# A change to a kernel

A Trainium2 kernel in raw Bass. Each change is traced through the code before it is run; then its result is given, and at the end why.

## The inputs

From the reference program:

~~~python
D_MODEL = 1024
BATCH = 1
SEQ = 1024
DEPTH = 1
MIX_WIDTH = D_MODEL
GDN_WIDTH = MIX_WIDTH // 2
GDN_HEAD_DIM = 64
GDN_HEADS = GDN_WIDTH // GDN_HEAD_DIM
GDN_CHUNK = 64
CONV_K = 5
SGU_WIDTH = MIX_WIDTH - GDN_WIDTH
SGU_GROUPS = 4
SGU_GROUP_DIM = SGU_WIDTH // SGU_GROUPS
SGU_CHUNK = 128
FF_DIM = 4 * D_MODEL
EPS = 1e-6
SPLIT_SIZES = (GDN_WIDTH, GDN_WIDTH, GDN_WIDTH, GDN_WIDTH,
               GDN_HEADS, GDN_HEADS, GDN_HEADS, GDN_HEADS,
               SGU_WIDTH, SGU_WIDTH)
SPLIT_POINTS = tuple(int(s) for s in np.cumsum(SPLIT_SIZES)[:-1])
IN_COLS = sum(SPLIT_SIZES)
_first_inputs = first_inputs
_narrow_inputs = first_inputs
CHUNK = 64
SSM_WIDTH = D_MODEL // 2
SSM_GROUP = 16
SSM_GROUPS = SSM_WIDTH // SSM_GROUP
SSM_STATE = 64
CONV_WIDTH = D_MODEL // 2
CONV_K_2 = 3
FFN_HIDDEN = ((8 * D_MODEL // 3 + 255) // 256) * 256
IN_COLS_2 = SSM_WIDTH + 3 * CONV_WIDTH + 2 * D_MODEL
ALPHA = (2.0 * DEPTH) ** 0.25
BETA = (8.0 * DEPTH) ** -0.25
def setup_inputs(seed=0):
    out = dict(first_inputs(seed))
    for name, value in second_inputs(seed + 1).items():
        if name != "x":
            out[name + "_2"] = value
    return out
def setup_inputs(seed=0):
    import zlib
    import numpy as np
    out = dict(_drawn_inputs(seed))
    spreads = {}
    factors = {'glu_b_2': 2.921}
    for name, (base, spread) in spreads.items():
        noise = np.random.default_rng([zlib.crc32(name.encode()), seed]).standard_normal(out[name].shape)
        drawn = base * np.exp(spread * noise) if base else spread * noise
        out[name] = __import__('jax').numpy.asarray(drawn.astype(out[name].dtype))
    for name, factor in factors.items():
        out[name] = (out[name] * factor).astype(out[name].dtype)
    return out
~~~

## The kernel

This version passes the check below. Parts that the changes do not touch are left out, as marked.

~~~python
from contextlib import ExitStack
import numpy as np
import concourse.bass as bass
from concourse import mybir
F32 = mybir.dt.float32
F32R = mybir.dt.float32r
ALU = mybir.AluOpType
ACT = mybir.ActivationFunctionType
AX_X = mybir.AxisListType.X
P = 128
SEQ = 1024
D = 1024
NT = SEQ // P
KT = D // P
BANKS = 8
HEADS, HD = 8, 64
GW = HEADS * HD
# ... lines 18 to 38 left out
ROUNDER = 12582912.0
LEVELS = 7
MASKS = 2 * LEVELS + 4
def shape_constants():
    i = np.arange(P)[:, None]
    j = np.arange(P)[None, :]
    out = np.zeros((P, MASKS, P), np.float32)
    for lv in range(LEVELS):
        b = 1 << lv
        low = (i // (2 * b) == j // (2 * b)) & ((i // b) % 2 == 1) & ((j // b) % 2 == 0)
        out[:, lv] = low
        out[:, LEVELS + lv] = low.T
    out[:, 2 * LEVELS] = i <= j
    out[:, 2 * LEVELS + 1] = i >= j
    out[:, 2 * LEVELS + 2] = i == j
    out[:, 2 * LEVELS + 3] = 1.0
    return out
G_NORM1 = 0
G_QKV = G_NORM1 + 16
G_ROWS = G_QKV + 48
G_SGU = G_ROWS + 17
G_Z = G_SGU + 8
G_SGT = G_Z + 8
G_GDN = G_SGT + 8
def gdn_order():
    both, batches = (0, 1), [(d, h) for d in (0, 1) for h in (0, 1)]
    order = [("sums", d) for d in both] + [("rows", *x) for x in batches]
# ... lines 66 to 74 stand in the diff
GDN_AT = gdn_order()
GDN_ROUND = len(GDN_AT)
assert GDN_ROUND % BANKS == 0
G_MIXT = G_GDN + NT * GDN_ROUND
G_WOUT = G_MIXT + 8
G_NORM2 = G_WOUT + 16
G_FF = G_NORM2 + 16
FF_ROUND = 24
FF_ROUNDS = FF // 512
G_NORM3 = G_FF + FF_ROUNDS * FF_ROUND
G_U = G_NORM3 + 16
G_SSM = G_U + 8
SSM_STEP = 12
SSM_ROUND = 2 * SSM_STEP
S_HC, S_WT, S_KALL, S_UT, S_W, S_Y = 0, 2, 4, 5, 6, 8
G_YT = G_SSM + SSM_ROUNDS * SSM_STEP
G_GLU = G_YT + 8
G_B = G_GLU + 8
G_MRG = G_B + 8
MRG_ROUND = 16
MRG_ROUNDS = 4
G_WO = G_MRG + MRG_ROUNDS * MRG_ROUND
G_LN1 = G_WO + 16
G_F2 = G_LN1 + 16
F2_ROUND = 24
def build(nc, A, out, consts):
    with ExitStack() as ctx:
# ... lines 102 to 106 left out
        ps = ctx.enter_context(nc.psum_tensor("ps", [P, BANKS, 512], F32))
        def area(at, *shape, parts=P):
            size = int(np.prod(shape))
            assert at + size <= WORDS
            v = sb[0:parts, at:at + size]
            if len(shape) == 2:
                v = v.rearrange("p (a b) -> p a b", b=shape[1])
            elif len(shape) == 3:
                v = v.rearrange("p (a b c) -> p a b c", b=shape[1], c=shape[2])
            return v
# ... lines 117 to 122 left out
        AT_X, AT_H, AT_W, AT_WORK, AT_CONST = 0, 8192, 16384, 24576, 46336
        X = area(AT_X, NT, D)
        H = area(AT_H, KT, SEQ)
# ... lines 126 to 128 left out
        ident, ones = masks[:, 2 * LEVELS + 2, :], masks[:, 2 * LEVELS + 3, :]
# ... lines 130 to 141 left out
        conv_taps = area(at + 4, 12, CONV_K)
        gdn_gain = area(at + 64, HD)
        dt_row = area(at + 128, 16)
        alog_row = area(at + 144, 16)
        rs_arg, rs_root, rs_y, rs_t = (area(at + 160 + 128 * n, 128) for n in range(4))
        assert at + 672 <= WORDS
        QKV = area(AT_WORK, NT, 3 * GW)
        Z = area(AT_X, NT, GW)
        SU = area(AT_X + 4096, NT, GW)
        SV = area(AT_WORK + 12288, NT, GW)
        O = SV
        TMP = AT_WORK + 16384
        raw = [area(TMP + 1028 * b, 1028) for b in range(2)]
        cv = [area(TMP + 2056 + 1024 * b, SEQ) for b in range(2)]
        GT = TMP + 4104
        wgate = area(GT, KT, 32)
        graw = area(GT + 256, NT, 32)
        gdec = area(GT + 512, NT, 16)
        gbeta = area(GT + 640, NT, 16)
        gt1 = area(GT + 768, NT, 16)
        gt2 = area(GT + 896, NT, 16)
        assert GT + 1024 <= AT_CONST
        sgu_w = area(TMP, SG, P)
        sq = area(TMP + 512, 1024)
        vst = area(TMP + 1536, 16)
        Lm, Tm, Um, Cm = ([area(AT_W + 1024 * (2 * n + d), HEADS, P) for d in range(2)] for n in range(4))
# ... lines 168 to 178 stand in the diff
        exin = [area(gd + 1024 + 64 * d, 3, HEADS) for d in range(2)]
        ex = [area(gd + 1152 + 64 * d, 3, HEADS) for d in range(2)]
        bege = [area(gd + 1280 + 64 * d, HEADS) for d in range(2)]
        egl = [area(gd + 1408 + 64 * d, 4) for d in range(2)]
        gnow = [area(gd + 1536 + 64 * d, HEADS) for d in range(2)]
        def batch(x, h):
            return x[:, h:HEADS:2]
        def half(x, head):
            lo = HD * (head % 2)
            return x[lo:lo + HD, head // 2, :]
        def level_columns(x, lv, d):
            width = 1 << lv
            return x.rearrange("p k (n a b) -> p k n a b", a=2, b=width)[:, :, :, d, :]
        mixT = H
        xin = area(AT_WORK, NT, D)
        Hs = [split_area(f"H_{n}", AT_H + 8192 * q, KT, SEQ) for q, n in enumerate(("hi", "lo"))]
        ffs = [split_area(f"ff_{n}", AT_WORK + 4096 * q, 4, SEQ) for q, n in enumerate(("hi", "lo"))]
        ws = [[split_area(f"w{b}_{n}", AT_WORK + 8192 + 4096 * b + 2048 * q, 2048) for q, n in enumerate(("hi", "lo"))]
              for b in range(2)]
        wraw = [plain_area(f"wraw{b}", AT_WORK + 16384 + 2048 * b, 2048) for b in range(2)]
        fft = [plain_area(f"fft{b}", AT_WORK + 20480 + 512 * b, 512) for b in range(2)]
        xn = area(AT_WORK + 8192, NT, D)
        BZ = area(AT_WORK, WT, SEQ)
        U = area(AT_WORK + 4096, NT, W2)
        YA = area(AT_WORK + 4096, WT, SEQ)
        M = area(AT_WORK + 8192, KT, SEQ)
# ... lines 205 to 213 left out
        hids = [split_area(f"hid_{n}", AT_WORK + 2048 * q, 2, SEQ) for q, n in enumerate(("hi", "lo"))]
        ws2 = [[split_area(f"v{b}_{n}", AT_WORK + 4096 + 4096 * b + 2048 * q, 2048) for q, n in enumerate(("hi", "lo"))]
# ... lines 216 to 218 left out
        assert AT_WORK + 16384 + 6144 + 1024 <= AT_CONST + 2 * LEVELS * P
# ... lines 220 to 233 left out
        assert at2 + 576 <= AT_CONST + 2 * LEVELS * P
# ... lines 235 to 284 left out
        full = [sem(f"full{b}") for b in range(BANKS)]
        drained = [sem(f"drained{b}") for b in range(BANKS)]
# ... lines 287 to 313 left out
        gdn_vk = sem("gdn_vk")
# ... lines 315 to 339 left out
        def wait_full(eng, start, k, i=None, per=0):
            b, use = where(start, k, i, per)
            eng.wait_ge(full[b], use + 1)
            return b
        def wait_drained(eng, start, k, i=None, per=0):
            b, use = where(start, k, i, per)
            eng.wait_ge(drained[b], use + 1)
# ... lines 347 to 371 left out
        Z0 = 3 * GW
        SU0 = 4 * GW + 4 * HEADS
        slab_cols = [0, 512, 1024, SU0 + GW, SU0, Z0]
# ... lines 375 to 381 left out
        def _(sp):
# ... lines 383 to 396 left out
            sp.dma_start(wgate, w_in[:, 4 * GW:4 * GW + 32].rearrange("(k p) n -> p k n", p=P)).then_inc(wgate_in, 16)
# ... lines 398 to 461 left out
            def ssm_moves(i, last):
                for r in range(2):
# ... lines 464 to 469 left out
                    for lag in range(SUB):
                        rows = slice(SSM_C * lag, SSM_C * (lag + 1))
# ... lines 472 to 526 left out
        def _(pe):
            def turn(dst, src):
                return nc.tensor.transpose(dst, src, ident)
            def rows_to_features(start, src):
                for j in range(NT):
                    pe.wait_ge(norm_rows, norm_base[0] + j + 1)
                    for h in range(2):
# ... lines 534 to 537 left out
                        mm.then_inc(full[b], 1)
# ... lines 539 to 546 left out
            def feature_tile(slot, ft, start, k0, kts=KT, src=H):
                for h in range(2):
# ... lines 549 to 552 left out
                    mm.then_inc(full[b], 1)
            for ct in range(13):
# ... lines 555 to 559 left out
                if ct >= 1:
                    pe.wait_ge(silu_done, ct)
                    for h in range(2):
# ... lines 563 to 566 left out
                        mm.then_inc(full[b], 1)
            def row_tiles(slot, start, k0, kts=KT, src=H):
                for t in range(NT):
# ... lines 570 to 573 left out
                    mm.then_inc(full[b], 1)
# ... lines 575 to 583 left out
            mm.then_inc(full[b], 1)
            pe.wait_ge(sguw_in, 16)
            for t in range(NT):
# ... lines 587 to 591 left out
                mm.then_inc(full[b], 1)
            pe.wait_ge(slab_in[1], 16 * 3)
            row_tiles(1, G_Z, 0)
            for t in range(NT):
# ... lines 596 to 599 left out
                mm.then_inc(full[b], 1)
            pe.wait_ge(gdn_ready, 1)
            with pe.Fori(0, NT) as i:
                both, batches = range(2), [(d, h) for d in range(2) for h in range(2)]
                def bank(*key):
                    return wait_bank(pe, G_GDN, GDN_AT[key], i, GDN_ROUND)
                def ready(*key):
                    wait_drained(pe, G_GDN, GDN_AT[key], i, GDN_ROUND)
                def four(key, h, lhs, rhs, width=P):
                    b = bank(*key)
                    for q in range(4):
                        mm = nc.tensor.matmul(ps[:, b, q * width:(q + 1) * width], lhs(2 * q + h), rhs(2 * q + h),
                                              start=True, stop=True)
                    mm.then_inc(full[b], 1)
                for d in both:
                    tile = i if d == 0 else i * -1 + 7
                    b = bank("sums", d)
                    gt = gdec[:, bass.ds(tile, 1), 8 * d:8 * d + 8]
                    nc.tensor.matmul(ps[:, b, 0:8], masks[:, 2 * LEVELS + d, :], gt, start=True, stop=True)
                    nc.tensor.matmul(ps[:, b, 8:16], ones, gt, start=True, stop=True).then_inc(full[b], 1)
                for d, h in batches:
                    pe.wait_ge(gdn_go, i * 2 + d + 1)
                    four(("rows", d, h), h, lambda x: gnow[d][:, x:x + 1].broadcast_to([P, P]),
                         lambda x: masks[:, 2 * LEVELS + d, :])
                for n, name in enumerate(("keys", "queries")):
                    for d in both:
                        pe.wait_ge(gdn_stage, i * 2 + d + 1)
                        b = bank(name, d)
                        for q in range(4):
                            at = 8 * n + 2 * q
                            mm = turn(ps[:, b, q * P:(q + 1) * P], KQ[d][:, at:at + 2, :])
                        mm.then_inc(full[b], 1)
                for name, source, rhs in (("kk", "keys", KTr), ("kq", "queries", QTr)):
                    for d, h in batches:
                        ready(source, d)
                        four((name, d, h), h, lambda x: half(KTr[d], x), lambda x: half(rhs[d], x))
                for d, h in batches:
                    pe.wait_ge(gdn_t0, i * 4 + 2 * d + h + 1)
                    b = bank("U", 0, d, h)
                    for q in range(4):
                        mm = turn(ps[:, b, q * P:(q + 1) * P], Tm[d][:, 2 * q + h, :])
                    mm.then_inc(full[b], 1)
                for lv in range(1, LEVELS):
                    for d, h in batches:
# ... lines 644 to 649 stand in the diff
                        four(("T", lv, d, h), h, lambda x: Qt[d][:, x, :], lambda x: cols[:, x, :, :], HD)
                    for d, h in batches:
                        ready("T", lv, d, h)
                        b = bank("U", lv, d, h)
# ... lines 654 to 676 stand in the diff
                        nc.tensor.matmul(ps[:, b, q * HD:(q + 1) * HD], half(QdT[d], x), half(S[d], x),
                                         start=True, stop=False)
                        mm = nc.tensor.matmul(ps[:, b, q * HD:(q + 1) * HD], DTm[d][:, x, :], vnew[d][:, x, :],
                                              start=False, stop=True)
                    mm.then_inc(full[b], 1)
                for d in both:
                    b = bank("kv", d)
                    for x in range(HEADS):
                        lo = HD * (x % 2)
                        mm = nc.tensor.matmul(ps[lo:lo + HD, b, (x // 2) * HD:(x // 2 + 1) * HD], Kdec[d][:, x, :],
                                              vnew[d][:, x, :], start=True, stop=True)
                    mm.then_inc(full[b], 1)
            for t in range(NT):
                pe.wait_ge(mix_rows, t + 1)
                b = wait_bank(pe, G_MIXT, t)
                for q in range(4):
                    mm = turn(ps[:, b, q * P:(q + 1) * P], O[:, t, q * P:(q + 1) * P])
                mm.then_inc(full[b], 1)
            for t in range(NT):
                wait_drained(pe, G_MIXT, t)
            for n in range(2):
                pe.wait_ge(slab_in[n], 16 * 4)
                row_tiles(n, G_WOUT, 8 * n, src=mixT)
            rows_to_features(G_NORM2, xn)
            for k in range(8, 16):
                wait_drained(pe, G_NORM2, k)
# ... lines 703 to 708 left out
            def ff_round(i, last):
                start, at = at_round(G_FF, i, FF_ROUND)
                for ft in range(4):
# ... lines 712 to 714 left out
                    for h in range(2):
                        b = wait_bank(pe, start, 2 * ft + h, **at)
                        cols = slice((ft % 2) * P, (ft % 2) * P + P)
                        split_product(ps[:, b, :], lambda a, k: wv[a][:, k, cols],
                                      lambda a, k: Hs[a][:, k, h * 512:h * 512 + 512], KT).then_inc(full[b], 1)
                for k in range(8):
                    wait_drained(pe, start, k, **at)
                for h in range(2):
                    pe.wait_ge(w_lo, i * 4 + 2 + h + 1)
                    wv = [w.ap().rearrange("p (k n) -> p k n", n=512) for w in ws[h]]
                    for t in range(NT):
                        b = wait_bank(pe, start, 8 + 8 * h + t, **at)
                        split_product(ps[:, b, :], lambda a, k: ffs[a][:, k, t * P:(t + 1) * P],
                                      lambda a, k: wv[a][:, k, :], 4).then_inc(full[b], 1)
# ... lines 729 to 732 left out
            def product(start, k0, out_ap, terms, i=None, per=0):
# ... lines 734 to 736 left out
                mm.then_inc(full[b], 1)
# ... lines 738 to 740 left out
            def ssm_step(i, r):
                def bank(k):
                    return wait_bank(pe, G_SSM, SSM_STEP * r + k, i, SSM_ROUND)
                def ready(k):
                    wait_drained(pe, G_SSM, SSM_STEP * r + k, i, SSM_ROUND)
                pe.wait_ge(hc_in[r], i * 16 + 16)
                for h in range(2):
                    b = bank(S_HC + h)
# ... lines 749 to 751 left out
                    mm.then_inc(full[b], 1)
                pe.wait_ge(ssm_w, i * 2 + r + 1)
                for n, src in enumerate((wt_re, wt_im)):
                    b = bank(S_WT + n)
# ... lines 756 to 758 left out
                    mm.then_inc(full[b], 1)
                b = bank(S_KALL)
# ... lines 761 to 765 left out
                mm.then_inc(full[b], 1)
                pe.wait_ge(ssm_u, i * 2 + r + 1)
                b = bank(S_UT)
                for g in range(GE):
                    mm = turn(ps[:, b, g * P:(g + 1) * P], Uq[:, g, :])
                mm.then_inc(full[b], 1)
                for n, wl in enumerate((wl_re, wl_im)):
                    ready(S_WT + n)
                    ready(S_UT)
                    b = bank(S_W + n)
# ... lines 776 to 778 left out
                    mm.then_inc(full[b], 1)
                pe.wait_ge(toep_in, i * (32 * SUB) + (16 * SUB * (r + 1) + 16))
                pe.wait_ge(ssm_state, i * 2 + r + 1)
                for g in range(GE):
                    b = bank(S_Y + g)
# ... lines 784 to 787 left out
                    mm.then_inc(full[b], 1)
# ... lines 789 to 793 left out
            for j in range(NT):
                b = wait_bank(pe, G_YT, j)
                for q in range(4):
                    mm = turn(ps[:, b, q * P:(q + 1) * P], U[:, j, q * P:(q + 1) * P])
                mm.then_inc(full[b], 1)
# ... lines 799 to 812 left out
            with pe.Fori(0, MRG_ROUNDS) as i:
                pe.wait_ge(slab_in[1], i * 32 + 16 * 7)
                pe.wait_ge(slab_in[0], i * 32 + 16 * 8)
                for ft in range(2):
                    for h in range(2):
                        hc = slice(512 * h, 512 * h + 512)
                        k0 = 4 * (2 * ft + h)
                        ca = slice(ft * P, ft * P + P)
                        cb = slice(256 + ft * P, 256 + ft * P + P)
                        for n, (slot, cols, src, kts) in enumerate(((1, ca, H, 8), (1, cb, H, 8),
                                                                    (0, ca, YA, 4), (0, cb, BZ, 4))):
                            product(G_MRG, k0 + n, lambda b: ps[:, b, :],
                                    [(ring[slot][:, k, cols], src[:, k, hc]) for k in range(kts)], i, MRG_ROUND)
# ... lines 826 to 831 left out
            def ln_rows_to_features(start):
                for j in range(NT):
                    pe.wait_ge(ln_rows, j + 1)
                    for h in range(2):
# ... lines 836 to 839 left out
                        mm.then_inc(full[b], 1)
# ... lines 841 to 843 left out
            def f2_round(i, last):
                start, at = at_round(G_F2, i, F2_ROUND)
                for ft in range(2):
                    pe.wait_ge(v_lo, i * 3 + ft + 1)
                    wv = [w.ap().rearrange("p (k n) -> p k n", n=256) for w in ws2[ft]]
                    for h in range(2):
                        for n in range(2):
                            b = wait_bank(pe, start, 4 * ft + 2 * h + n, **at)
                            split_product(ps[:, b, :], lambda a, k: wv[a][:, k, P * n:P * n + P],
                                          lambda a, k: Hs[a][:, k, 512 * h:512 * h + 512], KT).then_inc(full[b], 1)
# ... lines 854 to 857 left out
                for t in range(NT):
                    for h in range(2):
                        b = wait_bank(pe, start, 8 + 2 * t + h, **at)
                        split_product(ps[:, b, :], lambda a, k: hids[a][:, k, t * P:(t + 1) * P],
                                      lambda a, k: wv[a][:, k, 512 * h:512 * h + 512], 2).then_inc(full[b], 1)
            rounds(pe, F2_ROUNDS, f2_round)
        @block.scalar
        def _(act):
# ... lines 866 to 881 left out
            def copy_features(start, dst_of):
                for j in range(NT):
                    for h in range(2):
                        b = wait_full(act, start, 2 * j + h)
                        nc.scalar.copy(dst_of(j, h), ps[:, b, :].rearrange("p (k c) -> p k c", c=P)
# ... lines 887 to 895 left out
            for ct in range(13):
                if ct < 12:
                    if ct >= 2:
                        act.wait_ge(conv_done, ct - 1)
                    for h in range(2):
                        b = wait_full(act, G_QKV, dense_at(ct) + h)
                        nc.scalar.copy(raw[ct % 2][:, 2 + 512 * h:514 + 512 * h], ps[:, b, :]).then_inc(drained[b], 1)
                if ct >= 1:
# ... lines 904 to 906 left out
                    for h in range(2):
                        b = wait_full(act, G_QKV, turn_at(c) + h)
                        nc.scalar.copy(QKV[:, 4 * h:4 * h + 4, c * P:(c + 1) * P],
# ... lines 910 to 925 left out
            for t in range(NT):
                b = wait_full(act, G_SGT, t)
                nc.scalar.copy(mixT[:, 4:8, :].rearrange("p k (j c) -> p k j c", j=8)[:, :, :, 16 * t:16 * t + 16],
                               ps[:, b, :].rearrange("p (k c j) -> p k j c", c=16, j=8)).then_inc(drained[b], 1)
            with act.Fori(0, NT) as i:
                both, batches = range(2), [(d, h) for d in range(2) for h in range(2)]
                def arrived(*key):
                    return wait_full(act, G_GDN, GDN_AT[key], i, GDN_ROUND)
                def drain(key, dst):
                    b = arrived(*key)
                    nc.scalar.copy(dst, ps[:, b, 0:dst.shape[1] * dst.shape[2]]
                                   .rearrange("p (k c) -> p k c", c=dst.shape[2])).then_inc(drained[b], 1)
                for d in both:
                    tile = i if d == 0 else i * -1 + 7
                    act.wait_ge(gdn_go, i * 2 + d + 1)
                    row = QKV[:, bass.ds(tile, 1), :]
                    nc.scalar.copy(KQ[d][:, 0:HEADS, :], row[:, :, GW:2 * GW].rearrange("p t (h e) -> p (t h) e", e=HD))
                    nc.scalar.copy(KQ[d][:, HEADS:, :], row[:, :, 0:GW].rearrange("p t (h e) -> p (t h) e", e=HD)
                                   ).then_inc(gdn_stage, 1)
                for d in both:
                    act.wait_ge(gdn_exin, i * 2 + d + 1)
                    nc.scalar.activation(ex[d], exin[d], ACT.Exp).then_inc(gdn_ex, 1)
                for d, h in batches:
                    b = arrived("rows", d, h)
                    lo = HD * h
                    nc.scalar.activation(QdT[d][lo:lo + HD], ps[lo:lo + HD, b, :].rearrange("p (k c) -> p k c", c=P),
                                         ACT.Exp).then_inc(gdn_rexp, 1)
                for name, dst in (("keys", KTr), ("queries", QTr)):
                    for d in both:
                        drain((name, d), dst[d])
                for d, h in batches:
                    act.wait_ge(gdn_din, i * 4 + 2 * d + h + 1)
                    nc.scalar.activation(batch(Cm[d], h), batch(Cm[d], h), ACT.Exp)
                    nc.scalar.activation(batch(DTm[d], h), batch(DTm[d], h), ACT.Exp).then_inc(gdn_dexp, 1)
                for d, h in batches:
# ... lines 961 to 975 stand in the diff
                nc.scalar.copy(mixT[:, 0:4, :].rearrange("p k (j c) -> p k j c", j=8)[:, :, :, 16 * t:16 * t + 16],
                               ps[:, b, :].rearrange("p (k c j) -> p k j c", c=16, j=8)).then_inc(drained[b], 1)
            def after_wout(j):
                wait_drained(act, G_WOUT, 8 + j)
            square_sums(X, after_wout)
            root(NT)
            def round_features(start, count):
                for j in range(NT):
                    for h in range(2):
                        b = wait_full(act, start, 2 * j + h)
                        nc.scalar.copy(Hs[0][:, 4 * h:4 * h + 4, j * P:(j + 1) * P],
                                       ps[:, b, :].rearrange("p (k c) -> p k c", c=P)).then_inc(feat_hi, 1)
            def round_slab(q, i):
                act.wait_ge(raw_in[q % 2], i * 32 + 16 * (q // 2 + 1))
                ff_slab_done(act, q - 2, i)
                nc.scalar.copy(ws[q % 2][0].ap(), wraw[q % 2]).then_inc(w_hi, 1)
            round_features(G_NORM2, 0)
            round_slab(0, 0)
            def ff_round(i, last):
                start, at = at_round(G_FF, i, FF_ROUND)
                for k in range(8):
                    b = wait_full(act, start, k, **at)
                    if isinstance(i, int) or k >= 2:
                        wait_drained(act, start, k - 2, **at)
                    else:
                        wait_drained(act, start - FF_ROUND, 6 + k, **at)
# ... lines 1002 to 1017 left out
            square_sums(X, after_ff, junk=area(AT_H, NT, D))
# ... lines 1019 to 1024 left out
            def ssm_step(i, r):
                n = i * 2 + r
                def drain(k, dst, parts, width):
                    b = wait_full(act, G_SSM, SSM_STEP * r + k, i, SSM_ROUND)
                    nc.scalar.copy(dst, ps[0:parts, b, 0:GE * width].rearrange("p (k c) -> p k c", c=width)
                                   ).then_inc(drained[b], 1)
# ... lines 1031 to 1038 left out
                drain(S_WT, wl_re, P, SSM_P)
                drain(S_WT + 1, wl_im, P, SSM_P)
                act.wait_ge(toep_in, i * (32 * SUB) + (16 * SUB * r + 16))
                drain(S_KALL, kall, SSM_C, P)
                drain(S_UT, uT, P, P)
            with act.Fori(0, SSM_ROUNDS // 2) as i:
                for h in range(2):
                    wait_drained(act, G_SSM - SSM_STEP, S_HC + h, i, SSM_ROUND)
                nc.scalar.copy(hc_bias[:, 0:1], bias_col[:, bass.ds(i, 1)])
                nc.scalar.copy(hc_bias[:, 1:2], bias_col[:, bass.ds(i + 4, 1)]).then_inc(hc_bias_set, 1)
# ... lines 1049 to 1061 left out
            with act.Fori(0, MRG_ROUNDS) as i:
                wait_drained(act, G_MRG - MRG_ROUND, 13, i, MRG_ROUND)
                nc.scalar.copy(bias_now[:, 0, :], bias_col[:, bass.ds(i * 2 + 12, 2)])
                nc.scalar.copy(bias_now[:, 1, :], bias_col[:, bass.ds(i * 2 + 20, 2)]).then_inc(bias_set, 1)
# ... lines 1066 to 1076 left out
            def layer_sums(waits, count):
                junk = area(AT_H, NT, D)
# ... lines 1079 to 1099 left out
            def round_slab2(q, i, waited=True):
                act.wait_ge(raw2_in[q], i * (32 if q < 2 else 16) + (32 if q < 2 else 16))
                nc.scalar.copy(ws2[q][0].ap(), wraw2[q]).then_inc(v_hi, 1)
            for q in range(3):
                round_slab2(q, 0)
            def f2_round(i, last):
                start, at = at_round(G_F2, i, F2_ROUND)
                for q in range(4):
# ... lines 1108 to 1114 left out
                    nc.scalar.copy(hids[0][:, q // 2, 512 * (q % 2):512 * (q % 2) + 512], hg[q % 2]).then_inc(hid_hi, 1)
# ... lines 1116 to 1127 left out
        def _(dve):
# ... lines 1129 to 1135 left out
            def inverse_root(n, factor=1.0):
# ... lines 1137 to 1141 left out
                then(V.tensor_tensor(t, y, y, ALU.mult))
                then(V.tensor_tensor(t, t, arg, ALU.mult))
                then(V.tensor_scalar(t, t, -0.5, 1.5, ALU.mult, ALU.add))
                then(V.tensor_tensor(y, y, t, ALU.mult))
            def rms_rows(src, dst, count):
                dve.wait_ge(gain_in, 16 * count)
                dve.wait_ge(norm_sums, count * NT)
                V.tensor_scalar(rs_arg[:, 0:NT], ssum, 1.0 / D, EPS, ALU.mult, ALU.add).then_inc(root_ask, 1)
                inverse_root(NT)
                for j in range(NT):
                    V.scalar_tensor_tensor(dst[:, j, :], src[:, j, :], rs_y[:, j:j + 1], gain,
                                           ALU.mult, ALU.mult).then_inc(norm_rows, 1)
# ... lines 1154 to 1160 left out
            for ct in range(12):
# ... lines 1162 to 1166 left out
                then(V.tensor_scalar(c, r[:, 0:SEQ], conv_taps[:, ct, 0:1], None, ALU.mult))
                for k in range(1, CONV_K):
                    ins = V.scalar_tensor_tensor(c, r[:, k:k + SEQ], conv_taps[:, ct, k:k + 1], c, ALU.mult, ALU.add)
# ... lines 1170 to 1177 left out
            for t in range(NT):
                qk = QKV[:, t, 0:2 * GW].rearrange("p (h e) -> p h e", e=HD)
                then(V.tensor_tensor(s3, qk, qk, ALU.mult))
# ... lines 1181 to 1185 left out
            then(V.tensor_scalar(y3[:, :, 0:8], y3[:, :, 0:8], HD ** -0.5, None, ALU.mult))
            for t in range(NT):
                qk = QKV[:, t, 0:2 * GW].rearrange("p (h e) -> p h e", e=HD)
                V.tensor_tensor(qk, qk, y3[:, t, :].unsqueeze(2).broadcast_to([P, 16, HD]), ALU.mult)
            def heads_of(rows, width):
                return rows.rearrange("p (g c) -> p g c", c=width)
            def group_sums(t, rows, width, count, scratch):
                r3 = heads_of(rows, width)
                then(V.tensor_tensor(scratch, r3, r3, ALU.mult))
                then(V.tensor_reduce(vst[:, 0:count], scratch, AX_X, ALU.add))
                return V.tensor_scalar(rs_arg[:, count * t:count * t + count], vst[:, 0:count], 1.0 / width, EPS,
                                       ALU.mult, ALU.add)
            def group_scale(t, rows, width, count):
                return V.tensor_tensor(heads_of(rows, width), heads_of(rows, width),
                                       rs_y[:, count * t:count * t + count].unsqueeze(2)
                                       .broadcast_to([P, count, width]), ALU.mult)
# ... lines 1202 to 1207 left out
            for t in range(NT):
                then(group_scale(t, SV[:, t, :], P, SG))
                V.tensor_tensor(heads_of(SV[:, t, :], P), heads_of(SV[:, t, :], P), sgu_vg, ALU.mult
# ... lines 1211 to 1215 left out
            then(V.tensor_scalar(gt1, gt2, -1.0, None, ALU.mult))
# ... lines 1217 to 1220 left out
            then(V.tensor_tensor(gt2, gt2, alog_row.unsqueeze(1).broadcast_to([P, NT, 16]), ALU.mult))
            then(V.tensor_scalar(gdec, gt2, -1.0, None, ALU.mult))
            V.tensor_copy(graw[:, 0:1, 0:1], graw[:, 0:1, 0:1]).then_inc(drained[b], 1)
            for t in range(NT):
# ... lines 1225 to 1230 left out
                then(V.tensor_tensor(u4, sq4, u4, ALU.mult))
# ... lines 1232 to 1234 left out
            for t in range(NT):
                then(group_scale(t, SU[:, t, :], P, SG))
                V.tensor_tensor(heads_of(SU[:, t, :], P), heads_of(SU[:, t, :], P), sgu_og, ALU.mult
# ... lines 1238 to 1240 left out
            V.memset(S[0].rearrange("p a b -> p (a b)"), 0.0)
            ins = V.memset(S[1].rearrange("p a b -> p (a b)"), 0.0)
            ins.then_inc(gdn_ready, 1)
            dve.wait_ge(gdn_ready, 1)
            with dve.Fori(0, NT) as i:
                own = [0]
                both, batches = range(2), [(d, h) for d in range(2) for h in range(2)]
                tris = [masks[:, 2 * LEVELS + d, :] for d in both]
# ... lines 1249 to 1253 left out
                def arrived(*key):
                    return wait_full(dve, G_GDN, GDN_AT[key], i, GDN_ROUND)
                def ready(*key):
                    wait_drained(dve, G_GDN, GDN_AT[key], i, GDN_ROUND)
                def view(b, c=P, n=4):
                    return ps[:, b, 0:n * c].rearrange("p (k c) -> p k c", c=c)
                def per_head(col, n=HEADS, width=HD):
                    return col.unsqueeze(2).broadcast_to([P, n, width])
                def level_mask(d, lv):
                    return masks[:, LEVELS * d + lv, :].unsqueeze(1).broadcast_to([P, 4, P])
                def rows_of(d, c0):
                    return QKV[:, bass.ds(tiles[d], 1), c0:c0 + GW].rearrange("p t (h e) -> p (t h) e", e=HD)
                def gates_of(x, d):
                    return x[:, bass.ds(tiles[d], 1), 8 * d:8 * d + 8].rearrange("p t h -> p (t h)")
                for d in both:
                    V.tensor_scalar(gnow[d], gates_of(gdec, d), 1.0, None, ALU.mult)
                    V.tensor_scalar(bege[d], gates_of(gbeta, d), 1.0, None, ALU.mult).then_inc(gdn_go, 1)
                for d in both:
                    b = arrived("sums", d)
                    V.tensor_copy(exin[d][:, 0:2, :], ps[:, b, 0:16].rearrange("p (a h) -> p a h", h=8)
                                  ).then_inc(drained[b], 1)
                    ready("sums", d)
                    V.tensor_tensor(exin[d][:, 2, :], exin[d][:, 1, :], exin[d][:, 0, :], ALU.subtract
                                    ).then_inc(gdn_exin, 1)
                dve.wait_ge(gdn_go, i * 2 + 2)
                for d, h in batches:
                    dve.wait_ge(gdn_rexp, i * 4 + 2 * d + h + 1)
                    b = arrived("rows", d, h)
                    hs = slice(h, HEADS, 2)
                    V.tensor_tensor(Rm[d][:, hs, :], view(b), per_head(exin[d][:, 0, hs], 4, P), ALU.subtract
                                    ).then_inc(drained[b], 1)
                    ready("rows", d, h)
                    V.tensor_scalar(Cm[d][:, hs, :], Rm[d][:, hs, :], -1.0, 0.0, ALU.mult, ALU.min)
                    V.tensor_scalar(DTm[d][:, hs, :], Rm[d][:, hs, :], 0.0, None, ALU.min).then_inc(gdn_din, 1)
                for d, h in batches:
                    hs = slice(h, HEADS, 2)
                    b = arrived("kk", d, h)
                    dve.wait_ge(gdn_dexp, i * 4 + 2 * d + h + 1)
                    V.tensor_tensor(Lm[d][:, hs, :], view(b), Cm[d][:, hs, :], ALU.mult).then_inc(drained[b], 1)
                    ready("kk", d, h)
                    chain(V.tensor_tensor(Lm[d][:, hs, :], Lm[d][:, hs, :], per_head(bege[d][:, hs], 4, P), ALU.mult))
                    chain(V.tensor_tensor(Tm[d][:, hs, :], Lm[d][:, hs, :], level_mask(d, 0), ALU.mult))
                    V.tensor_tensor(Tm[d][:, hs, :], ident.unsqueeze(1).broadcast_to([P, 4, P]), Tm[d][:, hs, :],
                                    ALU.subtract).then_inc(gdn_t0, 1)
                def cut(lv, d, h):
                    hs = slice(h, HEADS, 2)
                    V.tensor_tensor(Cm[d][:, hs, :], Lm[d][:, hs, :], level_mask(d, lv), ALU.mult).then_inc(gdn_c, 1)
                for d, h in batches:
                    cut(1, d, h)
                for d, h in batches:
                    hs = slice(h, HEADS, 2)
                    b = arrived("kq", d, h)
                    V.tensor_tensor(DTm[d][:, hs, :], view(b), DTm[d][:, hs, :], ALU.mult).then_inc(drained[b], 1)
                def between(lv):
                    if lv == 1:
                        for d in both:
                            V.tensor_tensor(Vb[d], rows_of(d, 2 * GW), per_head(bege[d]), ALU.mult)
# ... lines 1311 to 1320 stand in the diff
                            ready("kq", d, 0)
                            V.tensor_tensor(QdT[d], QdT[d], QTr[d], ALU.mult)
                            V.tensor_tensor(DTm[d], DTm[d], tris[d].unsqueeze(1).broadcast_to([P, HEADS, P]),
                                            ALU.mult).then_inc(gdn_qd, 1)
                    if lv == 4:
                        for d in both:
                            for x in range(2):
                                lo = HD * x
                                ins = V.tensor_copy(egl[d][lo:lo + HD, :], ex[d][lo:lo + HD, 1, :]
                                                    .rearrange("p (m a) -> p m a", a=2)[:, :, x])
# ... lines 1331 to 1351 stand in the diff
                        orow = batch(O[:, bass.ds(tiles[d], 1), :].rearrange("p t (h e) -> p (t h) e", e=HD), h)
                        V.tensor_tensor(orow, orow, view(b, HD), ALU.add).then_inc(drained[b], 1)
                    chain(V.tensor_tensor(S[d], S[d], per_head(egl[d], 4), ALU.mult))
                for d in both:
                    b = arrived("kv", d)
                    V.tensor_tensor(S[d], S[d], view(b, HD), ALU.add).then_inc(drained[b], 1)
                assert own[0] == GDN_OWN, own[0]
            for d in range(2):
                for key in (("o", d, 0), ("o", d, 1), ("kv", d)):
                    wait_drained(dve, G_GDN + (NT - 1) * GDN_ROUND, GDN_AT[key])
            V.memset(vst, 0.0).then_inc(gdn_over, 1)
            dve.wait_ge(gdn_over, 1)
            sq8 = heads_of(sq[:, 0:512], HD)
            for t in range(NT):
                ins = group_sums(t, O[:, t, :], HD, HEADS, sq8)
            ins.then_inc(root_ask, 1)
            inverse_root(NT * HEADS)
            for t in range(NT):
                o3 = heads_of(O[:, t, :], HD)
                then(group_scale(t, O[:, t, :], HD, HEADS))
                then(V.tensor_tensor(o3, o3, gdn_gain.unsqueeze(1).broadcast_to([P, HEADS, HD]), ALU.mult))
                V.tensor_tensor(O[:, t, :], O[:, t, :], Z[:, t, :], ALU.mult).then_inc(mix_rows, 1)
            dve.wait_ge(xin_in, 32)
            for h in range(2):
                for t in range(NT):
                    b = wait_full(dve, G_WOUT, 8 * h + t)
                    V.tensor_tensor(X[:, t, 512 * h:512 * h + 512], xin[:, t, 512 * h:512 * h + 512], ps[:, b, :],
# ... lines 1379 to 1383 left out
            def rest_features(start, count):
                for j in range(NT):
                    for h in range(2):
                        dve.wait_ge(feat_hi, 16 * count + 2 * j + h + 1)
                        b = wait_full(dve, start, 2 * j + h)
                        part = (slice(None), slice(4 * h, 4 * h + 4), slice(j * P, (j + 1) * P))
                        V.tensor_tensor(Hs[1][part], ps[:, b, :].rearrange("p (k c) -> p k c", c=P),
                                        Hs[0][part].bitcast(F32), ALU.subtract).then_inc(drained[b], 1)
            def rest_slab(q, i):
                dve.wait_ge(w_hi, i * 4 + q + 1)
                V.tensor_tensor(ws[q % 2][1].ap(), wraw[q % 2], ws[q % 2][0].ap().bitcast(F32), ALU.subtract
# ... lines 1395 to 1397 left out
            def ff_round(i, last):
                start, at = at_round(G_FF, i, FF_ROUND)
                for k in range(8):
                    dve.wait_ge(square_done, i * 8 + k + 1)
                    part = (slice(None), k // 2, slice((k % 2) * 512, (k % 2) * 512 + 512))
                    V.tensor_copy(ffs[0][part], fft[k % 2]).then_inc(ff_hi, 1)
                    dve.wait_ge(ff_hi, i * 8 + k + 1)
                    V.tensor_tensor(ffs[1][part], fft[k % 2], ffs[0][part].bitcast(F32), ALU.subtract
# ... lines 1406 to 1422 left out
            mul, add, sub = ALU.mult, ALU.add, ALU.subtract
# ... lines 1424 to 1465 left out
            def power_rows(first, count, by):
                lo, hi = slice(1, 1 + count), slice(first, first + count)
# ... lines 1468 to 1471 left out
                tt2(t0, pw_re[:, lo, :], xr, mul)
                tt2(t1, pw_im[:, lo, :], xi, mul)
                tt2(pw_re[:, hi, :], t0, t1, sub)
                tt2(t0, pw_re[:, lo, :], xi, mul)
                tt2(t1, pw_im[:, lo, :], xr, mul)
# ... lines 1477 to 1513 left out
            for j in range(NT):
                b = wait_full(dve, G_U, j)
                V.tensor_tensor(U[:, j, :], ps[:, b, :], u_row, add).then_inc(drained[b], 1)
# ... lines 1517 to 1522 left out
            def ssm_step(i, r, own):
# ... lines 1524 to 1557 left out
                Uv = U[:, :, bass.ds(n0 * (GE * SSM_C), GE * SSM_C)].rearrange("p j (g c) -> p g j c", c=SSM_C)
# ... lines 1559 to 1634 left out
            for k in range(8):
                dve.wait_ge(sig_done, k + 1)
                hs = slice(512 * (k % 2), 512 * (k % 2) + 512)
# ... lines 1638 to 1640 left out
                V.tensor_tensor(YA[:, k // 2, hs], gT[:, k // 2, hs], sig[k % 4], mul).then_inc(drained[b], 1)
# ... lines 1642 to 1693 left out
            def f2_round(i, last):
                start, at = at_round(G_F2, i, F2_ROUND)
                for q in range(4):
# ... lines 1697 to 1700 left out
                    part = (slice(None), q // 2, slice(512 * (q % 2), 512 * (q % 2) + 512))
# ... lines 1702 to 1719 left out
def kernel(**inputs):
# ... lines 1721 to 1730 left out
    arrays["conv_wT"] = c(inputs["conv_w"][0].T)
    arrays["sgu_bT"] = c(inputs["sgu_b"][0].T)
# ... lines 1733 to 1739 left out
    arrays["bias_col"] = c(b_in[W2:].reshape(-1, P).T)
    arrays["glu_col"] = c(inputs["glu_b_2"][0].reshape(-1, P).T)
    arrays["conv_taps_2"] = c(inputs["conv_w_2"][0].T.reshape(WT, P, 3).transpose(1, 0, 2).reshape(P, WT * 3))
    arrays["lam_re"] = c(inputs["ssm_lambda_re_2"][0].T)
    arrays["lam_im"] = c(inputs["ssm_lambda_im_2"][0].T)
# ... lines 1745 to 1757 left out
~~~

## The check

Each version is built for the chip and then run in the instruction-level simulator with its race detector on. The run must end, and the outputs must be finite and agree with the reference within bounds. A version can fail by a data race, a semaphore race, a deadlock, NaN or inf, wrong values, a read of memory that it has not written, or a refusal by the build. The simulator fills memory that was never written with NaN and refuses most reads of bytes that still belong to an earlier tile.

## Change 1, to the kernel above

~~~diff
--- before.py
+++ after.py
@@ -66,9 +66,11 @@
     order += [("keys", d) for d in both] + [("queries", d) for d in both]
     order += [("kk", *x) for x in batches] + [("kq", *x) for x in batches] + [("U", 0, *x) for x in batches]
     for lv in range(1, LEVELS):
-        for name in ("Q", "T", "U"):
+        for name in ("Q", "T", "U") if lv < LEVELS - 1 else ("Q", "U"):
             order += [(name, lv, *x) for x in batches]
-    for name in ("u", "w", "wS", "o"):
+        if lv == 1:
+            order += [("kS", *x) for x in batches]
+    for name in ("v", "o"):
         order += [(name, *x) for x in batches]
     order += [("kv", d) for d in both]
     return {key: n for n, key in enumerate(order)}
@@ -168,11 +170,10 @@
         gd = AT_X + 4096
         Qt, DTm = ([area(gd + 1024 * (2 * n + d), HEADS, P) for d in range(2)] for n in range(2))
         Rm = Qt
-        KTr, QTr, QdT, wT = ([area(AT_H + 512 * (2 * n + d), 4, P) for d in range(2)] for n in range(4))
+        KTr, QTr, QdT = ([area(AT_H + 512 * (2 * n + d), 4, P) for d in range(2)] for n in range(3))
         KQ = [area(TMP + 1024 * d, 2 * HEADS, HD) for d in range(2)]
-        un = [x[:, 0:HEADS, :] for x in KQ]
         vnew = [x[:, HEADS:, :] for x in KQ]
-        Kbe, Kdec = ([area(TMP + 2048 + 512 * (2 * n + d), HEADS, HD) for d in range(2)] for n in range(2))
+        kS, Kdec = ([area(TMP + 2048 + 512 * (2 * n + d), HEADS, HD) for d in range(2)] for n in range(2))
         S = [area(TMP + 4096 + 256 * d, 4, HD) for d in range(2)]
         gd = AT_CONST + MASKS * P
         Vb = [area(gd + 512 * d, HEADS, HD) for d in range(2)]
@@ -644,6 +645,12 @@
                         pe.wait_ge(gdn_c, i * 24 + 4 * (lv - 1) + 2 * d + h + 1)
                         ready("U", lv - 1, d, h)
                         four(("Q", lv, d, h), h, lambda x: Cm[d][:, x, :], lambda x: Um[d][:, x, :])
+                    if lv == LEVELS - 1:
+                        for d, h in batches:
+                            ready("Q", lv, d, h)
+                            cols = level_columns(Qt[d], lv, 1 - d)
+                            four(("U", lv, d, h), h, lambda x: Tm[d][:, x, :], lambda x: cols[:, x, :, :], HD)
+                        continue
                     for d, h in batches:
                         ready("Q", lv, d, h)
                         cols = level_columns(Tm[d], lv, d)
@@ -654,23 +661,18 @@
                         for q in range(4):
                             mm = turn(ps[:, b, q * P:(q + 1) * P], Tm[d][:, 2 * q + h, :])
                         mm.then_inc(full[b], 1)
+                    if lv == 1:
+                        for d, h in batches:
+                            wait_drained(pe, G_GDN - GDN_ROUND, GDN_AT[("kv", d)], i, GDN_ROUND)
+                            four(("kS", d, h), h, lambda x: half(KTr[d], x), lambda x: half(S[d], x), HD)
                 for d in both:
                     pe.wait_ge(gdn_vk, i * 2 + d + 1)
                 for d, h in batches:
                     ready("U", LEVELS - 1, d, h)
-                    four(("u", d, h), h, lambda x: Um[d][:, x, :], lambda x: Vb[d][:, x, :], HD)
-                for d, h in batches:
-                    b = bank("w", d, h)
-                    for q in range(4):
-                        mm = nc.tensor.matmul(ps[HD * h:HD * h + HD, b, q * P:(q + 1) * P], Kbe[d][:, 2 * q + h, :],
-                                              Um[d][:, 2 * q + h, :], start=True, stop=True)
-                    mm.then_inc(full[b], 1)
-                for d, h in batches:
-                    ready("w", d, h)
-                    four(("wS", d, h), h, lambda x: half(wT[d], x), lambda x: half(S[d], x), HD)
+                    four(("v", d, h), h, lambda x: Um[d][:, x, :], lambda x: Vb[d][:, x, :], HD)
                 for d, h in batches:
                     pe.wait_ge(gdn_qd, i * 2 + d + 1)
-                    ready("wS", d, h)
+                    ready("v", d, h)
                     b = bank("o", d, h)
                     for q in range(4):
                         x = 2 * q + h
@@ -961,15 +963,12 @@
                     drain(("U", 0, d, h), batch(Um[d], h))
                 for lv in range(1, LEVELS):
                     for name, dst in (("Q", Qt), ("U", Um)):
+                        if (name, lv) == ("U", LEVELS - 1):
+                            break
                         for d, h in batches:
                             drain((name, lv, d, h), batch(dst[d], h))
                 for d, h in batches:
-                    drain(("u", d, h), batch(un[d], h))
-                for d, h in batches:
-                    b = arrived("w", d, h)
-                    lo = HD * h
-                    nc.scalar.copy(wT[d][lo:lo + HD], ps[lo:lo + HD, b, :].rearrange("p (k c) -> p k c", c=P)
-                                   ).then_inc(drained[b], 1)
+                    drain(("v", d, h), batch(vnew[d], h))
             root(NT * HEADS)
             for t in range(NT):
                 b = wait_full(act, G_MIXT, t)
@@ -1311,10 +1310,17 @@
                             dve.wait_ge(gdn_ex, i * 2 + d + 1)
                             chain(V.tensor_tensor(exin[d][:, 0, :], ex[d][:, 0, :], bege[d], ALU.mult))
                     if lv == 2:
+                        for d, h in batches:
+                            hs = slice(h, HEADS, 2)
+                            b = arrived("kS", d, h)
+                            V.tensor_tensor(kS[d][:, hs, :], view(b, HD), per_head(exin[d][:, 0, hs], 4), ALU.mult
+                                            ).then_inc(drained[b], 1)
                         for d in both:
-                            V.tensor_tensor(Kbe[d], rows_of(d, GW), per_head(exin[d][:, 0, :]), ALU.mult)
-                            V.tensor_tensor(Kdec[d], rows_of(d, GW), per_head(ex[d][:, 2, :]), ALU.mult
-                                            ).then_inc(gdn_vk, 1)
+                            V.tensor_tensor(Kdec[d], rows_of(d, GW), per_head(ex[d][:, 2, :]), ALU.mult)
+                        for d in both:
+                            for h in range(2):
+                                ready("kS", d, h)
+                            V.tensor_tensor(Vb[d], Vb[d], kS[d], ALU.subtract).then_inc(gdn_vk, 1)
                     if lv == 3:
                         for d in both:
                             ready("kq", d, 1)
@@ -1331,21 +1337,21 @@
                             chain(ins)
                 for d in both:
                     ready("queries", d)
-                for lv in range(1, LEVELS):
+                for lv in range(1, LEVELS - 1):
                     for d, h in batches:
                         hs = slice(h, HEADS, 2)
                         b = arrived("T", lv, d, h)
                         cols = level_columns(Tm[d], lv, d)[:, hs, :, :]
                         V.tensor_tensor(cols, cols, ps[:, b, 0:4 * HD].rearrange("p (k n b) -> p k n b", k=4, b=1 << lv),
                                         ALU.subtract).then_inc(drained[b], 1)
-                        if lv < LEVELS - 1:
-                            cut(lv + 1, d, h)
+                        cut(lv + 1, d, h)
                     between(lv)
+                lv = LEVELS - 1
                 for d, h in batches:
-                    ready("u", d, h)
-                    b = arrived("wS", d, h)
-                    V.tensor_tensor(batch(vnew[d], h), batch(un[d], h), view(b, HD), ALU.subtract
-                                    ).then_inc(drained[b], 1)
+                    b = arrived("U", lv, d, h)
+                    cols = level_columns(Um[d], lv, 1 - d)[:, slice(h, HEADS, 2), :, :]
+                    V.tensor_tensor(cols, cols, ps[:, b, 0:4 * HD].rearrange("p (k n b) -> p k n b", k=4, b=1 << lv),
+                                    ALU.subtract).then_inc(drained[b], 1)
                 for d in both:
                     for h in range(2):
                         b = arrived("o", d, h)
~~~

### Trace

1. The hunks, in order.
- `gdn_order`: the last level loses its `T` keys, four `kS` keys follow level 1, and `u`, `w`, `wS` become `v`. This moves bank slots, `GDN_ROUND` and all later `G_` bases.
- Areas: `wT`, `un` and `Kbe` go. `kS` takes `Kbe`'s words at TMP+2048 and TMP+2560.
- PE level loop: at level 6, `U` becomes a product of `Tm` and columns of `Qt`, width HD, then `continue`.
- PE: `kS` products after level 1's `U`, behind a `wait_drained` on the previous round's `kv`. The `u`, `w`, `wS` blocks become `v`, and `o` waits on `v`.
- ACT: the drain of level 6's `U` stops, the drains of `u` and `w` go, and `v` drains into `vnew`.
- DVE `between(2)`: `kS` is read from PSUM and scaled, `Kdec` is kept, `Vb` is reduced by `kS`, and `gdn_vk` moves to that subtraction.
- DVE main loop: `T` for levels 1 to 5, then a subtraction into columns of `Um` for level 6. The `vnew` subtraction goes.

2. Slot numbers within a round. `sums` 0-1, `rows` 2-5, `keys` 6-7, `queries` 8-9, `kk` 10-13, `kq` 14-17, `U0` 18-21, `Q1` 22-25, `T1` 26-29, `U1` 30-33, `kS` 34-37, `Q2` 38-41, `T2` 42-45, `U2` 46-49. Levels 3, 4 and 5 take 36 more, 50-85. `Q6` is 86-89, `U6` 90-93, `v` 94-97, `o` 98-101, `kv` 102-103. `GDN_ROUND` is 104, which is 13 times 8, so the assert on `BANKS` holds. The old total was 112. PE issues in exactly this order: `Q`, `T`, `U`, then `kS` at level 1; `Q`, `U` at level 6.

3. Does `gdn_c` still add up? `cut(1)` gives 4 and `cut(lv + 1, d, h)` for levels 1 to 5 gives 20, so 24 per trip, as `i * 24` expects. The `chain` calls are neither added nor removed by the diff, so `GDN_OWN` is unaffected. `gdn_vk` still rises twice per trip.

4. The `kS` operands. `half(KTr[d], x)` and `half(S[d], x)` both sit on partitions lo to lo+64, and the output is 128 by 64 per head, 256 fp32 columns for four heads, inside one bank. `KTr` is complete because `kk` waited `ready(source, d)` for the keys. The DVE product has one PSUM input, `view(b, HD)`, and a broadcast from SBUF, which is legal. Its factor `exin[d][:, 0, ...]` is set in `between(1)` by a `chain`.

5. Is `S` current when `kS` reads it? On trip 0 the wait points at slot G_GDN-104+102, that is G_GDN-2, a `G_SGT` slot drained before the loop; `S` is zeroed before `gdn_ready`. On trip 3 the wait names trip 2's `kv` slot, whose drain rides on `V.tensor_tensor(S[d], S[d], view(b, HD), ALU.add)`. On trip 7 it names trip 6's. That closes on the added wait.

6. Who frees the `kS` banks, and when? Banks rotate with period 8, so slot 34+n is followed in its bank by slot 42+n. Slot 42 is `T2` for (0,0), and slots 43 to 45 are the other three `T2`. PE acquires `T2`'s bank through `bank(*key)`, which is `wait_bank(pe, G_GDN, GDN_AT[key], i, GDN_ROUND)`. The body of `wait_bank` is left out; by its name, its place before each first write and the `drained` counters, it holds PE until the bank's previous occupant is drained. So `T2` needs `kS` drained.

7. Which instruction drains `kS`? Only the DVE line in `between`, under `if lv == 2:`, which does `b = arrived("kS", d, h)` and then `.then_inc(drained[b], 1)`. ACT's loop drains only `Q` and `U` at these levels. Could DVE reach that line before it needs `T2`? The DVE loop reads:
`for lv in range(1, LEVELS - 1):` / `for d, h in batches:` / `b = arrived("T", lv, d, h)` / ... / `between(lv)`.
Trip lv=1: DVE takes `T1`, cuts level 2, and runs `between(1)`, which writes `Vb` and `exin` and touches no `kS`. Trip lv=2: DVE first waits `arrived("T", 2, 0, 0)`, and only after all four `T2` are consumed does it call `between(2)`.

8. The two sides on trip i=0. PE finishes `U1`, issues `kS` into slots 34-37 once slots 26-29 (`T1`) are drained, which DVE has done, then issues `Q2` into 38-41 after ACT drains `U1` at 30-33. PE then reaches `T2` (0,0): slot 42 needs slot 34, `kS` (0,0), drained. DVE stands at `arrived("T", 2, 0, 0)`, a wait on `full` that only PE's `T2` raises. PE waits for DVE's drain, and DVE waits for PE's `T2`. ACT can drain `Q2` and then stops at `U2`, which PE has not issued. Neither queue can pass its own wait, so the cycle has no exit.

9. Did the old order have this cycle? There `Q2` was 34-37 and `T2` was 38-41, so `T2` followed `U1` at 30-33, drained by ACT with no dependence on DVE's level 2. The four inserted slots are what put `kS` eight before `T2`.

10. The remaining places. At level 6 the DVE write to `Um` columns follows ACT's last write of `Um`, because PE's `Q6` waited `ready("U", 5)` and the DVE waits on `full` for `U6`. The `U6` operands are ready by `ready("Q", 6)` for `Qt`, and `Tm` by the `ready("T", 5)` before `U5`. `Vb` minus `kS` waits on both `kS` drains, and the earlier `Vb` write precedes the `chain` in `between(1)`. `vnew` shares `KQ`'s upper half, which PE has finished transposing long before `v`. The algebra, beta V minus beta e^g K S, then multiplied by the inverse, agrees with the old difference.

11. Weighing. Arithmetic, counts and operands hold up. The one fault is the circular wait of step 8, met on the first trip of the GDN loop on every schedule, since both queues are in program order. The unseen body of `wait_bank` is the only reservation: if it did not wait for the old occupant, `T2` would overwrite unread `kS` banks instead. The forecast is a hang, with PE held before `T2` and DVE held on `T2`'s arrival.

Verdict before the run: it deadlocks (chance of passing: 3 in 100).

### Result

The version deadlocked.

~~~text
DeadlockException: Deadlock detected!
simulate(): machine quiescent with 30 timeline(s) still parked — deadlock:
  core 0 I-104: parked on SemWait { wait: SyncWait { sync_type: semaphore, id: 178, ant_name: Some("gdn_over"), wait_mode: sem_ge_imm, wait_value: Some(1), wait_reg: None }, receive_overhead_ns: 0 }
  core 0 I-1527: parked on SemWait { wait: SyncWait { sync_type: semaphore, id: 140, ant_name: Some("drained3"), wait_mode: sem_ge_reg, wait_value: None, wait_reg: Some("PE_tmp_1499") }, receive_overhead_ns: 29 }
  core 0 I-5135: parked on SemWait { wait: SyncWait { sync_type: semaphore, id: 136, ant_name: Some("full7"), wait_mode: sem_ge_reg, wait_value: None, wait_reg: Some("Activation_tmp_5126") }, receive_overhead_ns: 8 }
  core 0 I-6591: parked on SemWait { wait: SyncWait { sync_type: semaphore, id: 132, ant_name: Some("full3"), wait_mode: sem_ge_reg, wait_value: None, wait_reg: Some("DVE_tmp_6588") }, receive_overhead_ns: 7 }
[cut]
~~~

## Trying a fix

Step 8 found it. I-1527 (PE, `drained3`) and I-6591 (DVE, `full3`) meet at slot 42, bank (105+42)%8=3; I-5135 (ACT, `full7`) awaits slot 46. I-104 awaits `gdn_over`; the list is cut. `kS` must drain in `between(1)`, before `arrived("T", 2, ...)`, where its factor is ready.

~~~diff
--- before.py
+++ after.py
@@ -1310,5 +1310,4 @@
                             dve.wait_ge(gdn_ex, i * 2 + d + 1)
                             chain(V.tensor_tensor(exin[d][:, 0, :], ex[d][:, 0, :], bege[d], ALU.mult))
-                    if lv == 2:
                         for d, h in batches:
                             hs = slice(h, HEADS, 2)
@@ -1316,4 +1315,5 @@
                             V.tensor_tensor(kS[d][:, hs, :], view(b, HD), per_head(exin[d][:, 0, hs], 4), ALU.mult
                                             ).then_inc(drained[b], 1)
+                    if lv == 2:
                         for d in both:
                             V.tensor_tensor(Kdec[d], rows_of(d, GW), per_head(ex[d][:, 2, :]), ALU.mult)
~~~

PE can issue `kS` once `T1`, `U1` inputs and the previous `kv` are served, none of which needs `between(1)` to end, so DVE drains slots 34 to 37 before waiting for `T2`. Counts and areas stay the same. The `exin` product is chained before its new reader, and `ready("kS", d, h)` still guards `Vb`. The remaining risk is a race or wrong value in the level 6 product, which the hang hid; its operands and order check out. Chance of passing: 88 in 100.

The patched version passed the check.

The run confirms that draining `kS` in `between(1)` frees the banks and that the level 6 product then agrees with the reference; the patched version was not run on a chip. The patch cures the fault and keeps all of the change. DVE now scales all four `kS` before it takes the first `T` of level 2, although each of those `T` slots needs only the `kS` slot eight before it drained. "`kS` must drain in `between(1)`" is too strong: PE could issue `kS` after level 2's `U`, with its keys moved likewise. No other printed place needs mending.

## Why change 1 failed

The deciding rule comes from the code: a bank's drain may not sit behind a wait on that bank's next occupant. Before the change, `T` of level 2 followed `U` of level 1 in its bank, and ACT drained that without waiting for DVE's level 2 work. A chip would hang too: the waits are the program's own, and the debugging page of the Trainium skill lists unsatisfiable semaphore waits as a cause of hangs (not run).

The trace in hindsight. The forecast was right, and by the true cause. Step 8 decided it, on the slot count of step 2 and the position of the drain in step 7. Recounted, slots 34 and 42, the round of 104, the old round of 112 and `gdn_c` at 24 all hold.

Steps 6 and 8 rested on the left-out body of `wait_bank`. The park on `drained3` settles that doubt, since PE does wait for the old occupant. Step 10's closing of the level 6 columns, `Vb` and the algebra could not be tested by the failing run; the patched version keeps those lines and passes.

To carry over. When a change inserts products into a rotation of PSUM banks, find the slot that next takes each new bank and check that the draining engine reaches its drain before it waits on that later slot, or on anything that can come only after that slot is written.
